# A change to a kernel

A Trainium2 kernel in raw Bass. Each change is traced through the code before it is run; then its result is given, and at the end why.

## The inputs

From the reference program:

~~~python
D_MODEL = 1024
BATCH = 1
SEQ = 512
DEPTH = 1
NORM_EPS = 1e-6
NEG_INF = -1e30
TOP_BONUS = 1e9
NUM_BUCKETS = 32
T5_MAX_DISTANCE = 128
NSA_HEADS = 8
NSA_KV_GROUPS = 2
NSA_HEAD_DIM = 64
CMP_LEN = 32
CMP_STRIDE = 16
SEL_BLOCK = 64
SEL_TOPK = 16
WINDOW = 512
NSA_Q_BLOCK = 128
NSA_WIDTH = NSA_HEADS * NSA_HEAD_DIM
NSA_KV_WIDTH = NSA_KV_GROUPS * NSA_HEAD_DIM
N_NSA_BRANCH = 3
GLA_HEADS = 4
GLA_KEY_DIM = 64
GLA_VAL_DIM = 128
GLA_GATE_RANK = 16
GLA_GATE_TAU = 16.0
GLA_CHUNK = 64
MOBA_HEADS = 8
MOBA_HEAD_DIM = 64
MOBA_BLOCK = 256
MOBA_TOPK = 3
MOBA_Q_BLOCK = 32
MOBA_WIDTH = MOBA_HEADS * MOBA_HEAD_DIM
N_BRANCHES = 3
FFN_HIDDEN = ((8 * D_MODEL + 3 * 256 - 1) // (3 * 256)) * 256
D_IN = sum(SPLIT_SIZES)
kernel_name = 'hybrid_nsa_gla_moba_block'
_drawn_inputs = setup_inputs
def setup_inputs(seed: int = 0) -> dict:
    key = jax.random.key(seed)
    ks = jax.random.split(key, 22)
    L, dk = DEPTH, NSA_HEAD_DIM
    def nrm(k, shape, scale):
        return jax.random.normal(k, shape, jnp.float32) * scale
    return {
        'x': nrm(ks[0], (BATCH, SEQ, D_MODEL), 1.0),
        'rel_bias': nrm(ks[1], (NUM_BUCKETS, NSA_HEADS + MOBA_HEADS), 0.2),
        'norm_mix_pre': 1.0 + nrm(ks[2], (L, D_MODEL), 0.02),
        'norm_mix_post': 1.0 + nrm(ks[3], (L, D_MODEL), 0.02),
        'norm_ffn_pre': 1.0 + nrm(ks[4], (L, D_MODEL), 0.02),
        'norm_ffn_post': 1.0 + nrm(ks[5], (L, D_MODEL), 0.02),
        'w_in': nrm(ks[6], (L, D_MODEL, D_IN), D_MODEL ** -0.5),
        'nsa_pe_k': nrm(ks[7], (L, CMP_LEN, dk), 0.1),
        'nsa_pe_v': nrm(ks[8], (L, CMP_LEN, dk), 0.1),
        'nsa_cmp_k_w1': nrm(ks[9], (L, CMP_LEN * dk, dk), (CMP_LEN * dk) ** -0.5),
        'nsa_cmp_k_w2': nrm(ks[10], (L, dk, dk), dk ** -0.5),
        'nsa_cmp_v_w1': nrm(ks[11], (L, CMP_LEN * dk, dk), (CMP_LEN * dk) ** -0.5),
        'nsa_cmp_v_w2': nrm(ks[12], (L, dk, dk), dk ** -0.5),
        'gla_gate_w2': nrm(ks[13], (L, GLA_GATE_RANK, GLA_HEADS * GLA_KEY_DIM), GLA_GATE_RANK ** -0.5),
        'gla_gate_b': nrm(ks[14], (L, GLA_HEADS * GLA_KEY_DIM), 0.1),
        'gla_norm': 1.0 + nrm(ks[15], (L, GLA_VAL_DIM), 0.02),
        'w_branch_a': nrm(ks[16], (L, NSA_WIDTH, D_MODEL), NSA_WIDTH ** -0.5),
        'w_branch_b': nrm(ks[17], (L, GLA_HEADS * GLA_VAL_DIM, D_MODEL), (GLA_HEADS * GLA_VAL_DIM) ** -0.5),
        'w_branch_c': nrm(ks[18], (L, MOBA_WIDTH, D_MODEL), MOBA_WIDTH ** -0.5),
        'w_out': nrm(ks[19], (L, D_MODEL, D_MODEL), D_MODEL ** -0.5),
        'w_ffn_in': nrm(ks[20], (L, D_MODEL, 2 * FFN_HIDDEN), D_MODEL ** -0.5),
        'w_ffn_out': nrm(ks[21], (L, FFN_HIDDEN, D_MODEL), FFN_HIDDEN ** -0.5),
    }
def setup_inputs(seed=0):
    import zlib
    import numpy as np
    out = dict(_drawn_inputs(seed))
    spreads = {}
    factors = {'norm_mix_post': 3.635,
     'norm_ffn_pre': 3.462,
     'norm_ffn_post': 16.234,
     'nsa_pe_k': 34.768,
     'gla_norm': 3.809,
     'rel_bias': 2.716,
     'nsa_pe_v': 4.48}
    for name, (base, spread) in spreads.items():
        noise = np.random.default_rng([zlib.crc32(name.encode()), seed]).standard_normal(out[name].shape)
        drawn = base * np.exp(spread * noise) if base else spread * noise
        out[name] = jnp.asarray(drawn.astype(out[name].dtype))
    for name, factor in factors.items():
        out[name] = (out[name] * factor).astype(out[name].dtype)
    return out
~~~

## The kernel

This version passes the check below. Parts that the changes do not touch are left out, as marked.

~~~python
from contextlib import ExitStack
import numpy as np
import concourse.bass as bass
from concourse import mybir
F32 = mybir.dt.float32
F32R = mybir.dt.float32r
BF16 = mybir.dt.bfloat16
U16 = mybir.dt.uint16
U8 = mybir.dt.uint8
ALU = mybir.AluOpType
ACT = mybir.ActivationFunctionType
AX = mybir.AxisListType
P = 128
SEQ, D = 512, 1024
NT = SEQ // P
KD = D // P
HID = 2816
NF = HID // P
EPS = 1e-6
MASKED = -1e30
CHUNK = 1024
RAW_SLOTS, SPLIT_SLOTS = 4, 2
A_Q, A_KC, A_VC, A_KS, A_VS, A_KW, A_VW, A_G = 0, 512, 640, 768, 896, 1024, 1152, 1280
B_Q, B_K, B_V, B_R, B_LR = 1304, 1560, 1816, 2328, 2840
C_Q, C_K, C_V, M_G = 2856, 3368, 3880, 4392
STRAIGHT = ([("agl", 0), ("bq", 0), ("bq", 1), ("bk", 0), ("bk", 1)]
# ... lines 27 to 30 left out
C_MERGE = len(STRAIGHT)
N_GATES = 3 * KD
C_GATE = C_MERGE
C_BR = C_GATE + N_GATES
C_OUT = C_BR + N_GATES // 2
C_FIN = C_OUT + 8
C_FOUT = C_FIN + 2 * NF
N_CHUNKS = C_FOUT + NF
# ... lines 39 to 46 stand in the diff
KX_PARTS = [(odd, g) for odd in range(2) for g in range(2)]
LEVELS = [64, 32, 16, 8, 4, 2, 1]
def single_bank_chunks():
    index = {}
    for c, (kind, j) in enumerate(STRAIGHT):
        if kind not in ("bv", "br", "nv", "cv"):
            index[c] = len(index)
    return index
# ... lines 55 to 61 stand in the diff
PASSES = [(br, n) for n in range(8) for br in ("s", "w")] + [("m", n) for n in range(8, N_HEADS)]
# ... lines 63 to 69 left out
FIRST_OF = {head_units(n)[0]: n for n in range(N_HEADS)}
# ... lines 71 to 77 stand in the diff
            return ctx.enter_context(nc.semaphore(name))
        bank = [ctx.enter_context(nc.psum_tensor(f"bank{i}", [P, 512], F32)) for i in range(8)]
        def at(kib, name, shape, dt=F32):
            return nc.alloc_sbuf_tensor_at(name, shape, dt, offset=int(SBUF_BASE + kib * 1024))
        hh = at(0, "h_hi", [P, KD, SEQ], F32R)
        hl = at(16, "h_lo", [P, KD, SEQ], F32R)
        raw = at(32, "w_raw", [P, RAW_SLOTS, CHUNK])
        wh = at(48, "w_hi", [P, SPLIT_SLOTS, CHUNK], F32R)
        wl = at(56, "w_lo", [P, SPLIT_SLOTS, CHUNK], F32R)
        small = at(64, "small", [P, S_END])
        ident = at(67, "ident", [P, P])
        tri = at(67.5, "tri", [P, P])
        lmask = at(106, "lmask", [P, 8, P], U16)
        gate = at(69, "gate", [P, NT, 24])
        stat = at(69.5, "stat", [P, 96])
        minus_half = at(69.875, "minus_half", [P, 4])
# ... lines 94 to 114 stand in the diff
        kxh = at(140, "kx_hi", [P, 2, 8, 68], F32R)
# ... lines 116 to 118 left out
        gv = at(164, "gv", [P, NT, 512])
        gr = at(172, "gr", [P, NT, 512])
# ... lines 121 to 152 left out
        xn = at(144, "xn", [P, 2, D])
        junk = at(152, "junk", [P, 512])
        junk_x = at(154, "junk_x", [P, D])
        wfpost = at(160, "wfpost", [P, D])
        act = at(72, "act", [P, NF, SEQ])
# ... lines 158 to 164 stand in the diff
        w_hi = sem("w_hi")
        w_lo_pool, w_lo_dve = sem("w_lo_pool"), sem("w_lo_dve")
# ... lines 167 to 175 stand in the diff
        tm_done = sem("tm_done")
        tm_free = [sem(f"tm_free{t}") for t in range(NT)]
        aux_done = sem("aux_done")
        aux_free = [sem("aux_free6"), sem("aux_free7")]
# ... lines 180 to 184 left out
        ot_full = sem("ot_full")
# ... lines 186 to 192 stand in the diff
        ck_swap = [sem("ck_swap0"), sem("ck_swap1")]
        band_in = [sem("band_in0"), sem("band_in1")]
        bias_far, s_full, s_max, s_exp = sem("bias_far"), sem("s_full"), sem("s_max"), sem("s_exp")
# ... lines 196 to 230 left out
        def aux_full(eng, name):
            eng.wait_ge(aux_done, AUX_AT[name] + 1)
        def aux_out(eng, name):
            eng.wait_ge(aux_free[AUX_AT[name] % 2], AUX_AT[name] // 2 + 1)
        def aux_bank(name):
            return bank[6 + AUX_AT[name] % 2]
# ... lines 237 to 242 left out
        def input_bank(k):
            return bank[(k + 4) % 8]
        def single_bank(c):
            return bank[4 + SINGLE[c] % 2]
        def slot_of(kind, j=0):
            return STRAIGHT.index((kind, j))
        def head_column(n):
            return 4 * (n % 2) + n // 2 if n < 8 else n
# ... lines 251 to 262 left out
        def stat_of(u, k):
            i = UNITS[u][2]
# ... lines 265 to 271 stand in the diff
            return bank[6 + f % 2]
# ... lines 273 to 289 left out
        def transposed_hi(sa, t):
            for half in range(2):
                sa.wait_ge(n_T, 2 * t + half + 1)
                sa.activation(hh[:, 4 * half:4 * half + 4, P * t:P * t + P],
# ... lines 294 to 300 stand in the diff
                    sa.activation(probs(u), probs(u), ACT.Exp, bias=stat_of(u, 0), scale=-1.0,
                                  accum_out=stat_of(u, 1)).then_inc(s_exp, 1)
                v = u - T_LAG
                if 0 <= v < len(UNITS):
# ... lines 305 to 308 left out
                    sa.activation(pth[v % 3][:, 0:n], bank[2 + v % 2][:, 0:n], ACT.Copy).then_inc(t_hi, 1)
# ... lines 310 to 323 left out
                if u % 4 == 1 and 0 <= u // 4 - 1 < N_GATES:
# ... lines 325 to 328 left out
                    sa.activation(gl_out[:, f % 2, :], gate_bank(f)[:, :], ACT.Copy).then_inc(gl_copied, 1)
                    hi(C_GATE + f + 2)
        def transposed_lo(ve, t):
            for half in range(2):
                ve.wait_ge(n_hi, 2 * t + half + 1)
                ve.tensor_tensor(hl[:, 4 * half:4 * half + 4, P * t:P * t + P],
                                 bank[4 * half + t][:, :].rearrange("p (k c) -> p k c", k=4),
# ... lines 336 to 345 stand in the diff
            ve.tensor_tensor(pcs[:, :, :], pcs[:, :, :], cst[:, 0, :].unsqueeze(2).broadcast_to([P, 32, 32]),
                             ALU.subtract).then_inc(cs_sub, 1)
            ve.wait_ge(cs_exp, 1)
            link(ve.tensor_reduce(cst[:, 1, :], pcs[:, :, :], AX.X, ALU.add))
            link(ve.tensor_scalar(cst[:, 1, :], cst[:, 1, :], 1e-20, None, ALU.max))
            link(ve.reciprocal(cst[:, 2, :], cst[:, 1, :]))
            ve.wait_ge(gate_ready, 1)
            link(ve.tensor_tensor(cst[:, 3, :].rearrange("p (t h) -> p t h", t=NT),
                                  cst[:, 2, :].rearrange("p (t h) -> p t h", t=NT),
                                  gate[:, :, :].rearrange("p t (h b) -> p t h b", b=3)[:, :, :, 0], ALU.mult))
            ve.tensor_tensor(pcs[:, :, :], pcs[:, :, :], cst[:, 3, :].unsqueeze(2).broadcast_to([P, 32, 32]),
# ... lines 357 to 363 stand in the diff
                    n = P * (UNITS[u][2] + 1)
# ... lines 365 to 367 left out
                    if u in FIRST_OF:
                        ve.wait_ge(bias_far, k + 1)
                        ve.wait_ge(band_in[k % 2], 16 * (k // 2 + 1))
                    ve.tensor_tensor_reduce(probs(u), score_bank(u)[:, 0:n], fullb[:, k % 2, 512 - n:512],
                                            -1.0, 3e38, ALU.add, ALU.min, stat_of(u, 0)).then_inc(s_max, 1)
# ... lines 373 to 389 left out
                if 0 <= v < len(UNITS):
                    n = P * (v % 4 + 1)
                    ve.wait_ge(t_hi, v + 1)
                    ve.tensor_tensor(ptl[v % 3][:, 0:n], bank[2 + v % 2][:, 0:n], pth[v % 3][:, 0:n].bitcast(F32),
                                     ALU.subtract).then_inc(t_lo, 1)
# ... lines 395 to 397 left out
                if n is not None:
                    part = head_rows(n)[0]
                    ve.wait_ge(head_part, n + 1)
                    ve.tensor_tensor(part, output_bank(n)[0:64, :], part, ALU.add).then_inc(head_sum, 1)
                if u % 4 == 2 and 0 <= u // 4 - 1 < N_GATES:
# ... lines 403 to 408 stand in the diff
                for h in range(8):
                    g, p = h // 4, h % 4
                    out = bank[6 + t // 2][:, 256 * (t % 2) + 32 * h:256 * (t % 2) + 32 * h + 32]
                    for r in range(2):
                        last = mm(out, aqs[:, 2 * p + g, P * t:P * t + P], ckc[:, r, 32 * g:32 * g + 32],
# ... lines 414 to 425 left out
        def attention_pe(te, mm, three):
# ... lines 427 to 432 left out
            for u in range(STEPS):
                if u < len(UNITS):
                    br, n, i = UNITS[u]
                    cols, m = slice(P * i, P * i + P), P * (i + 1)
# ... lines 437 to 471 left out
                if u < len(UNITS):
# ... lines 473 to 479 left out
                    for k in (2 * r, 2 * r + 1):
                        last = three(gate_bank(f)[:, :], wh[:, c % 2, k * P:k * P + P], wl[:, c % 2, k * P:k * P + P],
                                     hh[:, k, :], hl[:, k, :], k == 0, k == KD - 1)
                    if r == UNITS_PER_GATE - 1:
# ... lines 484 to 497 stand in the diff
                sp.dma_start(gl_in[:, f % 4, :], gate_dram[f, :, :]).then_inc(gl_read[f % 4], 16)
            def swap(dst, src, done):
# ... lines 500 to 511 stand in the diff
                        for g in range(2):
                            swap(ak[:, 2 * s + g, 1, :], ak[:, 2 * s + g, 0, :], ak_swap)
                if c == slot_of("nv") + 4:
                    for t in range(NT):
                        sp.wait_ge(tm_free[t], TM_USE["nv"])
# ... lines 517 to 523 stand in the diff
            single_out(sp, slot_of("ck", 2))
# ... lines 525 to 547 left out
            first = C_BR + RAW_SLOTS
# ... lines 549 to 564 left out
            first = C_OUT + RAW_SLOTS
            with sp.Fori(0, (N_CHUNKS - first) // RAW_SLOTS) as i:
                for j in range(RAW_SLOTS):
                    c = first + j
                    sp.wait_ge(w_lo_dve, i * RAW_SLOTS + (c - RAW_SLOTS + 1 - C_MERGE))
                    sp.dma_start(raw[:, c % RAW_SLOTS, :],
                                 wpack[bass.ds(i * RAW_SLOTS + c, 1), :, :].rearrange("o p n -> (o p) n")
                                 ).then_inc(w_in[c % RAW_SLOTS], 16)
            for c in range(first + (N_CHUNKS - first) // RAW_SLOTS * RAW_SLOTS, N_CHUNKS):
                fetch(c)
            sp.dma_start(wfpost[:, :], rows_d[2, :, :]).then_inc(wfpost_in, 16)
            for t in range(NT):
                sp.wait_ge(out_ready, t + 1)
                sp.dma_start(out_d[0, t * P:(t + 1) * P, :], x1[:, t, :]).then_inc(stored, 16)
            sp.wait_ge(stored, 16 * NT)
        @block.gpsimd
        def _(pool):
# ... lines 582 to 595 stand in the diff
                landed(pool, s, c // RAW_SLOTS)
                pool.wait_ge(w_hi, c + 1)
                pool.tensor_tensor(wl[:, b, 0:n], raw[:, s, 0:n], wh[:, b, 0:n].bitcast(F32),
                                   ALU.subtract).then_inc(w_lo_pool, 1)
            def scale(u):
                n = P * (UNITS[u][2] + 1)
                pool.wait_ge(s_rcp, u // 4 + 1)
                pool.tensor_tensor(probs(u), probs(u), stat_of(u, 2).broadcast_to([P, n]), ALU.mult).then_inc(s_prob, 1)
            def head_low(n):
                part, hi_, lo_ = head_rows(n)
                pool.wait_ge(head_hi, n + 1)
                pool.tensor_tensor(lo_, part, hi_.bitcast(F32), ALU.subtract).then_inc(head_lo, 1)
            lo(0)
            lo(1)
            for c in range(C_MERGE):
                if c + 2 < C_MERGE:
                    lo(c + 2)
                k = c - slot_of("w1k")
                if 0 <= k < NT:
                    pool.wait_ge(o_ms, k + 1)
                    pool.tensor_tensor(stat[:, 32 + 4 * k:36 + 4 * k], stat[:, 16 + 4 * k:20 + 4 * k],
                                       minus_half[:, 0:4], ALU.pow).then_inc(o_rstd, 1)
# ... lines 618 to 629 left out
            def x_power(t):
                pool.wait_ge(x_ms, t + 1)
                pool.tensor_tensor(stat[:, 24 + t:25 + t], stat[:, 20 + t:21 + t], minus_half[:, 0:1],
                                   ALU.pow).then_inc(x_rstd, 1)
# ... lines 634 to 640 left out
            for t in range(NT):
                pool.wait_ge(z_ms, t + 1)
                pool.tensor_tensor(stat[:, 40 + t:41 + t], stat[:, 36 + t:37 + t], minus_half[:, 0:1],
# ... lines 644 to 650 stand in the diff
                n = WIDTH.get(STRAIGHT[c][0], CHUNK) if c < C_MERGE else CHUNK
                landed(sa, s, c // RAW_SLOTS)
# ... lines 653 to 685 stand in the diff
            for c in range(C_MERGE):
                kind, j = STRAIGHT[c]
                hi(c + 2)
                ps = single_bank(c) if c in SINGLE else None
# ... lines 690 to 692 left out
                if kind == "agl":
                    sa.activation(gsq[32:56, :], ps[32:56, :], ACT.Exp, scale=-1.0)
                    sa.activation(gsq[0:16, :], ps[0:16, :], ACT.Copy).then_inc(done, 1)
                elif kind == "bq":
                    sa.activation(gq[:, 512 * j:512 * j + 512], ps[:, :], ACT.Copy, scale=0.125).then_inc(done, 1)
# ... lines 698 to 705 left out
                elif kind in ("ks", "kw", "aq", "cq", "ck"):
                    first, second, factor = stacked(kind, j)
# ... lines 708 to 749 left out
                if c == 14:
                    for k in range(2):
                        aux_full(sa, f"kd{k}")
                        sa.activation(gz[:, 512 * k:512 * k + 512], aux_bank(f"kd{k}")[:, :],
                                      ACT.Copy).then_inc(aux_free[AUX_AT[f"kd{k}"] % 2], 1)
                if 15 <= c < 19:
# ... lines 756 to 759 left out
                    sa.activation(gsq[:, :], aux_bank(f"o{t}")[:, :], ACT.Square).then_inc(o_sq, 1)
                if c == 19:
                    for t in range(NT):
                        sa.wait_ge(ot_full, t + 1)
                        sa.activation(obh[:, :, P * t:P * t + P], bank[t][:, :].rearrange("p (h c) -> p h c", h=4),
# ... lines 765 to 770 stand in the diff
                if c == CMP_BACK:
                    for k in range(2):
                        sa.wait_ge(cs_tr, k + 1)
                        sa.activation(pcT[:, 2 * k:2 * k + 2, :].rearrange("p a b -> p (a b)"), bank[6 + k][:, :],
                                      ACT.Copy).then_inc(cs_T, 1)
# ... lines 776 to 847 left out
            for t in range(NT):
                sa.wait_ge(z_full, t + 1)
                for half in range(2):
                    if t + half > 0:
                        sa.wait_ge(z_sq, 2 * t + half)
                    sa.activation(junk[:, :], bank[4 * half + t][:, :], ACT.Square,
                                  accum_out=stat[:, 56 + 2 * t + half:57 + 2 * t + half]).then_inc(z_sq, 1)
        @block.vector
        def _(ve):
            chain = [0]
            def link(ins):
# ... lines 859 to 885 stand in the diff
                                        in1=hh[:, k, :].bitcast(F32), op0=ALU.mult,
                                        op1=ALU.subtract).then_inc(h_lo, 1)
            def lo(c):
                b = c % SPLIT_SLOTS
# ... lines 890 to 895 stand in the diff
                n = 512 // s
                if l == 0:
                    ve.wait_ge(ls_ready, 1)
                    aux_out(ve, "bT1")
# ... lines 900 to 903 left out
                ve.tensor_tensor(z[:, :, 0, :], ref, b[:, :, 0, :], ALU.subtract).then_inc(e_ready, 1)
                ve.tensor_tensor(z[:, :, 1, :], b[:, :, 1, :], ref, ALU.subtract).then_inc(e_ready, 1)
# ... lines 906 to 928 left out
            for c in range(C_MERGE):
                kind, j = STRAIGHT[c]
                ps = single_bank(c) if c in SINGLE else None
# ... lines 932 to 1000 left out
                if 15 <= c < 19:
# ... lines 1002 to 1006 left out
                            ve.tensor_copy(state[:, :, :], ps_s).then_inc(aux_free[AUX_AT["s0"] % 2], 1)
# ... lines 1008 to 1024 left out
                    for h in range(4):
                        ins = ve.scalar_tensor_tensor(out=gr[:, t, P * h:P * h + P], in0=ps_o[:, P * h:P * h + P],
# ... lines 1027 to 1047 left out
                if c == 20:
# ... lines 1049 to 1053 left out
                    ve.tensor_tensor(ckc[0:64, 1, :], ps_c[0:64, 0:64], ckc[0:64, 0, :].bitcast(F32),
                                     ALU.subtract).then_inc(cmp_ready, 1)
# ... lines 1056 to 1059 left out
                if c == FIRST_MOBA:
                    compressed_scores(ve, link)
# ... lines 1062 to 1068 stand in the diff
            for s in range(N_GATES):
# ... lines 1070 to 1101 left out
            def residual(t):
                ve.wait_ge(y_rstd, t + 1)
                for half in range(2):
                    ins = ve.scalar_tensor_tensor(out=x1[:, t, 512 * half:512 * half + 512],
# ... lines 1106 to 1192 left out
        def _(te):
            mm = nc.tensor.matmul
            rows_done = [0]
            def other_rows(ins):
                rows_done[0] += 1
                ins.then_inc(pe_rows, 1)
                te.wait_ge(pe_rows, rows_done[0])
            def three(out, lh, ll, rh, rl, start, stop):
                mm(out, ll, rh, start=start, stop=False, skip_group_check=True)
                mm(out, lh, rl, start=False, stop=False, skip_group_check=True)
                return mm(out, lh, rh, start=False, stop=stop, skip_group_check=True)
            def feature_major(out, b, nk=KD, xh=hh, xl=hl, at_=0):
                for k in range(nk):
                    cols = slice(at_ + k * P, at_ + k * P + P)
# ... lines 1207 to 1237 stand in the diff
                    te.wait_ge(aux_free[n % 2], n // 2)
                else:
                    te.wait_ge(h_lo, 8)
            def level(l):
                for t in range(NT):
# ... lines 1243 to 1246 left out
                    for h in (0, 2, 1, 3):
# ... lines 1248 to 1250 left out
                        cols = slice(512 * p + P * t, 512 * p + P * t + P)
# ... lines 1252 to 1255 left out
            def token_major(c):
# ... lines 1257 to 1259 left out
                for t in range(NT):
# ... lines 1261 to 1263 left out
                    for k in range(nk):
                        cols = slice(k * width, k * width + width)
# ... lines 1266 to 1298 left out
            for c in range(C_MERGE):
# ... lines 1300 to 1373 left out
                if c == 20:
                    te.wait_ge(hid_ready, 1)
                    aux_free_for("cmp")
                    ps = aux_bank("cmp")
# ... lines 1378 to 1383 stand in the diff
                    compressed_transposes(te)
            attention_pe(te, mm, three)
# ... lines 1386 to 1402 left out
            for m in range(8):
# ... lines 1404 to 1410 left out
                for t in range(NT):
                    for k in range(2):
                        kk = 2 * q + k
                        cols = slice(512 * k, 512 * k + 512)
# ... lines 1415 to 1436 left out
            def down(k, t, start, stop):
                b, bw = k % 2, (C_FOUT + k) % 2
                for half in range(2):
                    cols = slice(512 * half, 512 * half + 512)
# ... lines 1441 to 1473 left out
            te.wait_ge(a_lo, NF)
# ... lines 1475 to 1492 stand in the diff
    return np.ascontiguousarray(np.stack(masks, 1).astype(np.uint16))
def pack_weights(a):
    w, out = a["w_in"][0], []
    packed = np.zeros((N_CHUNKS, P, CHUNK), np.float32)
# ... lines 1497 to 1499 left out
    cols = {"bq": (B_Q, P), "bk": (B_K, P), "kc": (A_KC, P), "vc": (A_VC, P), "ks": (A_KS, P), "kw": (A_KW, P),
            "cq": (C_Q, P), "ck": (C_K, P), }
    for kind, j in STRAIGHT:
# ... lines 1503 to 1505 left out
        elif kind in cols:
# ... lines 1507 to 1510 left out
        elif kind in ("bv", "br", "cv"):
            at = {"bv": B_V, "br": B_R, "cv": C_V}[kind]
            out.append(tiles(w[256 * j:256 * j + 256, at:at + 512]))
        elif kind == "nv":
            rows = w[512 * j:512 * j + 512]
# ... lines 1516 to 1523 left out
    for n in range(KD):
        for b, name in enumerate(("w_branch_a", "w_branch_b", "w_branch_c")):
            rows = a[name][0][:, P * n:P * n + P]
            if b == 0:
                rows = rows.reshape(2, 4, 64, P).transpose(1, 0, 2, 3).reshape(512, P)
# ... lines 1529 to 1542 left out
def pack_small(a):
    s = np.zeros((P, S_END), np.float32)
# ... lines 1545 to 1557 stand in the diff
    import concourse.bacc as bacc
    from concourse.bass_utils import run_bass_kernel_spmd
    a = {k: np.asarray(v) for k, v in inputs.items()}
# ... lines 1561 to 1567 stand in the diff
            for n, v in arrays.items()]
    args.append(nc.dram_tensor("x_out", (1, SEQ, D), F32, kind="ExternalOutput").ap())
    program(nc, *args)
    return run_bass_kernel_spmd(nc, [arrays], core_ids=[0]).results[0]["x_out"]
~~~

## The check

Each version is built for the chip and then run in the instruction-level simulator with its race detector on. The run must end, and the outputs must be finite and agree with the reference within bounds. A version can fail by a data race, a semaphore race, a deadlock, NaN or inf, wrong values, a read of memory that it has not written, or a refusal by the build. The simulator fills memory that was never written with NaN and refuses most reads of bytes that still belong to an earlier tile.

## Change 1, to the kernel above

~~~diff
--- before.py
+++ after.py
@@ -39,8 +39,14 @@
 WIDTH = {"agl": KD * 64}
 FIRST_MOBA = STRAIGHT.index(("cq", 0))
 CMP_BACK = FIRST_MOBA + 4
-S_GNORM, S_GB, S_W2, S_REL, S_PEK, S_PEV, S_CK2, S_CV2, S_PRE, S_END = 0, 1, 257, 513, 529, 561, 593, 657, 721, 729
-D0, D_TABLE = 544, 1056
+S_GNORM, S_GB, S_W2, S_FAR, S_PEK, S_PEV, S_CK2, S_CV2, S_PRE, S_END = 0, 1, 257, 513, 529, 561, 593, 657, 721, 729
+S_REL, S_BACK = S_CK2, S_CV2
+D_BACK, D_CMP, D_NEAR, N_CMP = 527, 1008, 384, 56
+def bucket_of(distance):
+    n = np.maximum(distance, 1).astype(np.float32)
+    large = 16 + (np.log(n / np.float32(16)) / np.float32(np.log(8.0)) * 16).astype(np.int32)
+    return np.where(distance < 16, distance, np.minimum(large, 31))
+BUCKET_FROM = [int(np.nonzero(bucket_of(np.arange(256)) == b)[0][0]) for b in range(16, 32)]
 GELU_1 = 2 * (2 / np.pi) ** 0.5
 GELU_3 = GELU_1 * 0.044715
 SBUF_BASE = 16512
@@ -55,7 +61,7 @@
 SINGLE = single_bank_chunks()
 TM_USE = {"bv": 0, "br": 1, "ot": 2, "nv": 3, "cv": 4}
 AUX = (["gates", "z0", "z1", "bT0", "bT1"] + [f"lv{l}_{t}" for l in range(8) for t in range(NT)]
-       + ["kd0", "kd1", "o0", "s0", "o1", "s1", "o2", "s2", "o3", "cmp"])
+       + ["kd0", "kd1", "o0", "s0", "o1", "s1", "o2", "s2", "o3", "cmp", "cbias"])
 AUX_AT = {name: i for i, name in enumerate(AUX)}
 TILE_ORDER = (3, 2, 1, 0)
 N_HEADS = 16
@@ -71,7 +77,7 @@
 LAST_OF = {head_units(n)[1]: n for n in range(N_HEADS)}
 UNITS_PER_GATE = len(UNITS) // N_GATES
 assert UNITS_PER_GATE * N_GATES == len(UNITS) and UNITS_PER_GATE == 4
-def program(nc, wpack, small_d, rows_d, onehot_d, mask_d, x_d, out_d):
+def program(nc, wpack, small_d, rows_d, mask_d, x_d, out_d):
     ctx = ExitStack()
     with ctx:
         def sem(name):
@@ -94,21 +100,20 @@
         gsq = at(70, "gsq", [P, 512])
         obh = at(72, "ob_hi", [P, 4, SEQ], F32R)
         obl = at(80, "ob_lo", [P, 4, SEQ], F32R)
-        band = at(88, "band", [P, 16, 256])
+        dist = at(88, "dist", [P, D_CMP])
+        near = at(92, "near", [P, D_NEAR])
+        cbt = at(93.5, "cbt", [2 * N_CMP, 4, P])
+        flip = at(95.5, "flip", [2 * N_CMP, 2 * N_CMP])
         fullb = at(104, "fullb", [P, 2, 512])
-        c31 = at(66.875, "c31", [P, 16])
         ghid = at(104, "ghid", [64, 6, P])
-        cmpb = at(108, "cmpb", [P, NT, 8, 32])
+        cmpb = at(108, "cmpb", [P, 4, 2 * N_CMP])
         gl_out = at(108, "gl_out", [P, 2, SEQ])
         gl_in = at(144, "gl_in", [P, 4, SEQ])
-        band_dram = nc.dram_tensor("bias_bands", (16, P, 256), F32, kind="Internal").ap()
+        near_dram = nc.dram_tensor("near_bias", (16, P, D_NEAR), F32, kind="Internal").ap()
+        dist_dram = nc.dram_tensor("distance_bias", (8, D_CMP), F32, kind="Internal").ap()
         ob_dram = nc.dram_tensor("gla_out", (2, P, 4 * SEQ), F32, kind="Internal").ap()
         gate_dram = nc.dram_tensor("gate_logits", (N_GATES, P, SEQ), F32, kind="Internal").ap()
         xs = at(112, "xs", [P, NT, D])
-        onehot = at(128, "onehot", [97, D_TABLE], BF16)
-        rel3 = at(136, "rel3", [97, 16], BF16)
-        relb = at(136.25, "relb", [96, 3, 16], BF16)
-        relr = at(136.5, "relr", [96, 2, 16])
         aqs = at(112, "aqs", [P, 8, SEQ], F32R)
         ak = at(128, "ak", [P, 4, 2, SEQ], F32R)
         av = at(144, "av", [P, NT, 4, P], F32R)
@@ -158,7 +163,7 @@
         ash = at(116, "as_hi", [P, 2, SEQ], F32R)
         asl = at(120, "as_lo", [P, 2, SEQ], F32R)
         silu = at(124, "silu", [P, 2, SEQ])
-        small_in, onehot_in, mask_in = sem("small_in"), sem("onehot_in"), sem("mask_in")
+        small_in, mask_in = sem("small_in"), sem("mask_in")
         x_in = [sem(f"x_in{t}") for t in range(NT)]
         xr_in, posts_in, wfpost_in, stored = sem("xr_in"), sem("posts_in"), sem("wfpost_in"), sem("stored")
         w_in = [sem(f"w_in{s}") for s in range(RAW_SLOTS)]
@@ -167,9 +172,9 @@
         w_used = sem("w_used")
         const_ready, zeros_ready = sem("const_ready"), sem("zeros_ready")
         dchain = sem("dchain")
-        rel_ready, table_full, table_out = sem("rel_ready"), sem("table_full"), sem("table_out")
+        dist_ready, near_ready, flip_ready = sem("dist_ready"), sem("near_ready"), sem("flip_ready")
+        dist_out, near_out, cbt_in = sem("dist_out"), sem("near_out"), sem("cbt_in")
         sq_act, ms_ready, rstd_ready, xn_ready = sem("sq_act"), sem("ms_ready"), sem("rstd_ready"), sem("xn_ready")
-        xn_act = sem("xn_act")
         xT_full, h_hi, h_lo = sem("xT_full"), sem("h_hi"), sem("h_lo")
         s_free = [sem("s_free4"), sem("s_free5")]
         s_hi = sem("s_hi")
@@ -186,7 +191,6 @@
         hid_u, hid_e, hid_ready, cmp_ready = sem("hid_u"), sem("hid_e"), sem("hid_ready"), sem("cmp_ready")
         cs_full, cs_sub, cs_exp, cs_prob, cs_tr, cs_T = (sem("cs_full"), sem("cs_sub"), sem("cs_exp"),
                                                          sem("cs_prob"), sem("cs_tr"), sem("cs_T"))
-        band_out, c31_ready = sem("band_out"), sem("c31_ready")
         ob_out, ob_back = sem("ob_out"), sem("ob_back")
         v_hi = sem("v_hi")
         ak_swap = sem("ak_swap")
@@ -265,7 +269,7 @@
             return ast[:, u // 4 % 3, k, i:i + 1]
         def far_bias(eng, n):
             h = head_column(n)
-            eng.tensor_copy(fullb[:, n % 2, 0:256], c31[:, h:h + 1].broadcast_to([P, 256])).then_inc(bias_far, 1)
+            eng.tensor_copy(fullb[:, n % 2, 0:256], small[:, S_FAR + h:S_FAR + h + 1].broadcast_to([P, 256])).then_inc(bias_far, 1)
         def score_bank(u):
             return bank[u % 2]
         def gate_bank(f):
@@ -294,7 +298,7 @@
                               bank[4 * half + t][:, :].rearrange("p (k c) -> p k c", k=4),
                               ACT.Copy).then_inc(n_hi, 1)
         def attention_act(sa, hi):
-            sa.wait_ge(band_out, 16)
+            sa.wait_ge(near_out, 16)
             for u in range(STEPS):
                 if u < len(UNITS):
                     sa.wait_ge(s_max, u + 1)
@@ -336,10 +340,12 @@
                                  hh[:, 4 * half:4 * half + 4, P * t:P * t + P].bitcast(F32),
                                  ALU.subtract).then_inc(n_lo, 1)
         def compressed_scores(ve, link):
+            aux_out(ve, "cbias")
+            by_head = cmpb[:, :, :].rearrange("p q (a r) -> p (q a) r", a=2)
             for t in range(NT):
                 ve.wait_ge(cs_full, t // 2 + 1)
                 ins = ve.tensor_tensor(pcs[:, 8 * t:8 * t + 8, :], bank[6 + t // 2][:, 256 * (t % 2):256 * (t % 2) + 256]
-                                       .rearrange("p (h n) -> p h n", h=8), cmpb[:, t, :, :], ALU.add)
+                                       .rearrange("p (h n) -> p h n", h=8), by_head[:, :, 24 - 8 * t:56 - 8 * t], ALU.add)
                 link(ins)
             link(ve.tensor_reduce(cst[:, 0, :], pcs[:, :, :], AX.X, ALU.max))
             link(ve.tensor_scalar(cst[:, 0, :], cst[:, 0, :], -1e29, None, ALU.max))
@@ -357,7 +363,7 @@
                              ALU.mult).then_inc(cs_prob, 1)
         def attention_dve(ve, link, lo):
             ve.wait_ge(ob_out, 32)
-            ve.wait_ge(band_out, 16)
+            ve.wait_ge(near_out, 16)
             for u in range(STEPS):
                 if u < len(UNITS):
                     k = UNITS[u][1]
@@ -403,6 +409,7 @@
                     lo(C_GATE + u // 4 + 1)
         def compressed_scores_pe(te, mm):
             te.wait_ge(cmp_ready, 9)
+            aux_out(te, "cbias")
             single_out(te, slot_of("aq", 3))
             single_out(te, slot_of("aq", 2))
             for t in range(NT):
@@ -484,14 +491,15 @@
                         last.then_inc(w_used, 1)
         @block.sync
         def _(sp):
-            sp.dma_start(small[:, :], small_d[:, :]).then_inc(small_in, 16)
             for t in range(NT):
                 sp.dma_start(xs[:, t, :], x_d[t * P:(t + 1) * P, :]).then_inc(x_in[t], 16)
+            sp.dma_start(small[:, :], small_d[:, :]).then_inc(small_in, 16)
             def fetch(c):
                 if c >= RAW_SLOTS:
                     sp.wait_ge(w_hi, c - RAW_SLOTS + 1)
                     lo_split(sp, c - RAW_SLOTS)
-                sp.dma_start(raw[:, c % RAW_SLOTS, :], wpack[c, :, :]).then_inc(w_in[c % RAW_SLOTS], 16)
+                n = WIDTH.get(STRAIGHT[c][0], CHUNK) if c < C_MERGE else CHUNK
+                sp.dma_start(raw[:, c % RAW_SLOTS, 0:n], wpack[c, :, 0:n]).then_inc(w_in[c % RAW_SLOTS], 16)
             def load_logits(f):
                 if f >= 4:
                     sp.wait_ge(d_sig, f - 3)
@@ -500,12 +508,21 @@
                 sp.dma_start(dst[64:128].bitcast(F32), src[0:64].bitcast(F32)).then_inc(done, 16)
                 sp.dma_start(dst[0:64].bitcast(F32), src[64:128].bitcast(F32)).then_inc(done, 16)
             def near_bias(n):
-                sp.dma_start(fullb[:, n % 2, 256:512], band_dram[head_column(n), :, :]).then_inc(band_in[n % 2], 16)
+                skewed = bass.AP(near_dram.tensor, head_column(n) * P * D_NEAR + P - 1, [[D_NEAR - 1, P], [1, 256]])
+                sp.dma_start(fullb[:, n % 2, 256:512], skewed).then_inc(band_in[n % 2], 16)
             for c in range(C_GATE + RAW_SLOTS):
-                if c == RAW_SLOTS:
-                    sp.wait_ge(table_out, 10)
-                    sp.dma_start(band_dram.rearrange("h p c -> p h c"), band[:, :, :]).then_inc(band_out, 16)
                 fetch(c)
+                if c == 8:
+                    sp.wait_ge(dist_ready, 18)
+                    sp.dma_start(dist_dram[:, :], dist[64:72, :]).then_inc(dist_out, 16)
+                if c == 10:
+                    sp.wait_ge(near_ready, 18)
+                    sp.dma_start(near_dram, near[64:80, :].unsqueeze(1).broadcast_to([16, P, D_NEAR])).then_inc(near_out, 16)
+                if c == 12:
+                    sp.wait_ge(dist_out, 16)
+                    for a in range(2):
+                        rows = bass.AP(dist_dram.tensor, a * D_CMP, [[16, N_CMP], [2 * D_CMP, 4], [1, P]])
+                        sp.dma_start(cbt[N_CMP * (1 - a):N_CMP * (2 - a), :, :], rows).then_inc(cbt_in, 16)
                 for s, kind in enumerate(("ks", "kw")):
                     if c == slot_of(kind) + 6:
                         single_out(sp, slot_of(kind))
@@ -517,7 +534,7 @@
                     sp.dma_start(ob_dram[0, :, :], obh[:, :, :].rearrange("p k n -> p (k n)").bitcast(F32)).then_inc(ob_out, 16)
                     sp.dma_start(ob_dram[1, :, :], obl[:, :, :].rearrange("p k n -> p (k n)").bitcast(F32)).then_inc(ob_out, 16)
             sp.wait_ge(cmp_ready, 9)
-            sp.wait_ge(band_out, 16)
+            sp.wait_ge(near_out, 16)
             near_bias(0)
             near_bias(1)
             single_out(sp, slot_of("ck", 3))
@@ -582,14 +599,20 @@
             pool.memset(ident[:, :], 0.0).then_inc(zeros_ready, 1)
             pool.memset(tri[:, :], 1.0 / 16).then_inc(zeros_ready, 1)
             pool.memset(minus_half[:, :], -0.5).then_inc(zeros_ready, 1)
-            pool.wait_ge(zeros_ready, 3)
+            pool.memset(flip[:, :], 0.0).then_inc(zeros_ready, 1)
+            pool.wait_ge(zeros_ready, 4)
             pool.affine_select(out=ident[:, :], in_=ident[:, :], compare_op=ALU.not_equal, fill=1.0, base=0,
                                pattern=[[-1, P]], channel_multiplier=1).then_inc(const_ready, 1)
             pool.affine_select(out=tri[:, :], in_=tri[:, :], compare_op=ALU.is_ge, fill=0.0, base=0,
                                pattern=[[1, P]], channel_multiplier=-1).then_inc(const_ready, 1)
             pool.memset(attnT[:, :, :, :], 0.0).then_inc(const_ready, 1)
-            pool.wait_ge(ms_ready, 1)
-            pool.tensor_tensor(stat[:, 4:8], stat[:, 0:4], minus_half[:, 0:4], ALU.pow).then_inc(rstd_ready, 1)
+            pool.wait_ge(const_ready, 3)
+            pool.affine_select(out=flip[:, :], in_=flip[:, :], compare_op=ALU.not_equal, fill=1.0, base=1 - 2 * N_CMP,
+                               pattern=[[1, 2 * N_CMP]], channel_multiplier=1).then_inc(flip_ready, 1)
+            pool.wait_ge(flip_ready, 1)
+            for t in range(NT):
+                pool.wait_ge(ms_ready, t + 1)
+                pool.tensor_tensor(stat[:, 4 + t:5 + t], stat[:, t:t + 1], minus_half[:, 0:1], ALU.pow).then_inc(rstd_ready, 1)
             def lo(c):
                 s, b = c % RAW_SLOTS, c % SPLIT_SLOTS
                 n = WIDTH.get(STRAIGHT[c][0], CHUNK)
@@ -644,7 +667,6 @@
                                    ALU.pow).then_inc(z_rstd, 1)
         @block.scalar
         def _(sa):
-            sa.dma_start(onehot[:, :].bitcast(U16), onehot_d[:, :]).then_inc(onehot_in, 16)
             sa.dma_start(lmask[:, :, :], mask_d[:, :, :]).then_inc(mask_in, 16)
             def hi(c):
                 s, b = c % RAW_SLOTS, c % SPLIT_SLOTS
@@ -653,33 +675,18 @@
                 if c >= SPLIT_SLOTS:
                     sa.wait_ge(w_used, c - SPLIT_SLOTS + 1)
                 sa.activation(wh[:, b, 0:n], raw[:, s, 0:n], ACT.Copy).then_inc(w_hi, 1)
-            for t in (2, 3):
+            for i, t in enumerate((1, 3)):
                 sa.wait_ge(x_in[t], 16)
-                if t == 3:
-                    sa.wait_ge(sq_act, 1)
-                sa.activation(gr[:, 0:2, :].rearrange("p a b -> p (a b)"), xs[:, t, :], ACT.Square,
+                sa.activation(gr[:, 2 * i:2 * i + 2, :].rearrange("p a b -> p (a b)"), xs[:, t, :], ACT.Square,
                               accum_out=stat[:, 12 + t:13 + t]).then_inc(sq_act, 1)
+            hi(0)
             sa.wait_ge(small_in, 16)
-            for i in range(10):
-                sa.wait_ge(table_full, i + 1)
-                ps = bank[i % 8]
-                if i < 2:
-                    for k in range(2):
-                        ins = sa.activation(cmpb[:, 2 * i + k].rearrange("p h n -> p n h"),
-                                            ps[:, 256 * k:256 * k + 256].rearrange("p (n h) -> p n h", h=8),
-                                            ACT.Copy)
-                else:
-                    ins = sa.activation(band[:, :, 32 * (i - 2):32 * (i - 1)].rearrange("p h c -> p c h"),
-                                        ps[:, :].rearrange("p (c h) -> p c h", h=16), ACT.Copy)
-                ins.then_inc(table_out, 1)
-            sa.wait_ge(rstd_ready, 1)
-            sa.activation(xs[:, 1, :], xs[:, 1, :], ACT.Copy, scale=stat[:, 5:6]).then_inc(xn_act, 1)
-            hi(0)
-            hi(1)
             for k in range(KD):
                 sa.wait_ge(xT_full, k + 1)
                 sa.activation(hh[:, k, :], input_bank(k)[:, :], ACT.Copy,
                               scale=small[:, S_PRE + k:S_PRE + k + 1]).then_inc(h_hi, 1)
+                if k == 1:
+                    hi(1)
             def prep_exp(l):
                 sa.wait_ge(e_ready, 2 * l + 2)
                 sa.activation(zz[:, l % 2, :], zz[:, l % 2, :], ACT.Exp).then_inc(ex_ready, 1)
@@ -765,6 +772,10 @@
                                       ACT.Copy, scale=small[:, S_GNORM:S_GNORM + 1]).then_inc(ot_hi, 1)
                     sa.wait_ge(hid_u, 1)
                     sa.activation(ghid[:, 3, :], ghid[:, 2, :], ACT.Exp, scale=-1.0).then_inc(hid_e, 1)
+                if c == 21:
+                    aux_full(sa, "cbias")
+                    sa.activation(cmpb[:, :, :], aux_bank("cbias")[:, 0:8 * N_CMP].rearrange("p (q a) -> p q a", q=4),
+                                  ACT.Copy).then_inc(aux_free[AUX_AT["cbias"] % 2], 1)
                 if c == FIRST_MOBA + 1:
                     sa.wait_ge(cs_sub, 1)
                     sa.activation(pcs[:, :, :], pcs[:, :, :], ACT.Exp).then_inc(cs_exp, 1)
@@ -859,27 +870,29 @@
                 chain[0] += 1
                 ins.then_inc(dchain, 1)
                 ve.wait_ge(dchain, chain[0])
+            def x_sum(t):
+                ve.wait_ge(x_in[t], 16)
+                link(ve.tensor_tensor_reduce(gv[:, t:t + 2, :].rearrange("p a b -> p (a b)"), xs[:, t, :],
+                                             xs[:, t, :], 1.0, 0.0, ALU.mult, ALU.add, stat[:, 12 + t:13 + t]))
+            def x_average(t):
+                if t % 2:
+                    ve.wait_ge(sq_act, t // 2 + 1)
+                ve.tensor_scalar(stat[:, t:t + 1], stat[:, 12 + t:13 + t], 1.0 / D, EPS, ALU.mult,
+                                 ALU.add).then_inc(ms_ready, 1)
+            def x_scale(t):
+                ve.wait_ge(rstd_ready, t + 1)
+                ve.tensor_scalar(xs[:, t, :], xs[:, t, :], stat[:, 4 + t:5 + t], None, ALU.mult).then_inc(xn_ready, 1)
+            x_sum(0)
+            x_average(0)
+            x_average(1)
+            x_scale(0)
+            x_sum(2)
+            x_average(2)
+            x_scale(1)
+            x_average(3)
+            x_scale(2)
+            x_scale(3)
             ve.wait_ge(small_in, 16)
-            rel = small[0:96, S_REL:S_REL + 16]
-            link(ve.tensor_copy(relb[:, 0, :], rel))
-            link(ve.tensor_tensor(relr[:, 0, :], rel, relb[:, 0, :], ALU.subtract))
-            link(ve.tensor_copy(relb[:, 1, :], relr[:, 0, :]))
-            link(ve.tensor_tensor(relr[:, 1, :], relr[:, 0, :], relb[:, 1, :], ALU.subtract))
-            link(ve.tensor_copy(relb[:, 2, :], relr[:, 1, :]))
-            for k in range(3):
-                ve.tensor_copy(rel3[32 * k:32 * k + 32, :], relb[32 * k:32 * k + 32, k, :]).then_inc(rel_ready, 1)
-            ve.memset(rel3[96:97, :], MASKED).then_inc(rel_ready, 1)
-            for t in range(2):
-                ve.wait_ge(x_in[t], 16)
-                link(ve.tensor_tensor_reduce(gv[:, 2 * t:2 * t + 2, :].rearrange("p a b -> p (a b)"), xs[:, t, :],
-                                             xs[:, t, :], 1.0, 0.0, ALU.mult, ALU.add, stat[:, 12 + t:13 + t]))
-            ve.wait_ge(sq_act, 2)
-            ve.tensor_scalar(stat[:, 0:4], stat[:, 12:16], 1.0 / D, EPS, ALU.mult, ALU.add).then_inc(ms_ready, 1)
-            ve.wait_ge(rstd_ready, 1)
-            for t in (0, 2, 3):
-                ve.tensor_scalar(xs[:, t, :], xs[:, t, :], stat[:, 4 + t:5 + t], None, ALU.mult).then_inc(xn_ready, 1)
-            ve.wait_ge(table_out, 10)
-            ve.tensor_copy(c31[:, :], band[:, :, 0]).then_inc(c31_ready, 1)
             for k in range(KD):
                 ve.wait_ge(h_hi, k + 1)
                 ve.scalar_tensor_tensor(out=hl[:, k, :], in0=input_bank(k)[:, :], scalar=small[:, S_PRE + k:S_PRE + k + 1],
@@ -890,6 +903,22 @@
                 ve.wait_ge(w_hi, c + 1)
                 ve.tensor_tensor(wl[:, b, :], raw[:, c % RAW_SLOTS, :], wh[:, b, :].bitcast(F32),
                                  ALU.subtract).then_inc(w_lo_dve, 1)
+            def distance_bias():
+                ve.memset(dist[64:72, 0:D_BACK], MASKED).then_inc(dist_ready, 1)
+                ve.tensor_copy(dist[64:72, D_BACK:D_BACK + 16], small[64:72, S_REL:S_REL + 16]).then_inc(dist_ready, 1)
+                for b, (first, end) in enumerate(zip(BUCKET_FROM, BUCKET_FROM[1:] + [D_CMP - D_BACK])):
+                    ve.tensor_copy(dist[64:72, D_BACK + first:D_BACK + end],
+                                   small[64:72, S_REL + 16 + b:S_REL + 17 + b].broadcast_to([8, end - first])
+                                   ).then_inc(dist_ready, 1)
+            def near_bias():
+                ve.memset(near[64:80, 256:D_NEAR], MASKED).then_inc(near_ready, 1)
+                ve.tensor_copy(near[64:80, 240:256], small[64:80, S_BACK:S_BACK + 16]).then_inc(near_ready, 1)
+                for b, (first, end) in enumerate(zip(BUCKET_FROM, BUCKET_FROM[1:] + [256])):
+                    ve.tensor_copy(near[64:80, 256 - end:256 - first],
+                                   small[64:80, S_REL + 16 + b:S_REL + 17 + b].broadcast_to([16, end - first])
+                                   ).then_inc(near_ready, 1)
+            distance_bias()
+            near_bias()
             def gla_sub(l):
                 s = LEVELS[l]
                 z, b = level_view(zz[:, l % 2, :], s), level_view(bT[:, :], s)
@@ -1062,7 +1091,6 @@
                 if c + 2 >= C_MERGE:
                     lo(c + 2)
             ve.wait_ge(cmp_ready, 9)
-            ve.wait_ge(c31_ready, 1)
             far_bias(ve, 0)
             far_bias(ve, 1)
             attention_dve(ve, link, lo)
@@ -1207,31 +1235,13 @@
                     last = three(out, wh[:, b, cols], wl[:, b, cols], xh[:, k, :], xl[:, k, :],
                                  k == 0, k == nk - 1)
                 return last
-            te.wait_ge(small_in, 16)
-            te.wait_ge(onehot_in, 16)
-            te.wait_ge(rel_ready, 4)
-            for i in range(10):
-                if i >= 8:
-                    te.wait_ge(table_out, i - 7)
-                if i < 2:
-                    for k in range(64):
-                        t, n = 2 * i + k // 32, k % 32
-                        d = P * t - 16 * n - 31 + D0
-                        last = mm(bank[i][:, 8 * k:8 * k + 8], onehot[:, d:d + P], rel3[:, 0:8], start=True, stop=True)
-                else:
-                    for k in range(32):
-                        d = P - (32 * (i - 2) + k) + D0
-                        last = mm(bank[i % 8][:, 16 * k:16 * k + 16], onehot[:, d:d + P], rel3[:, :],
-                                  start=True, stop=True)
-                last.then_inc(table_full, 1)
             te.wait_ge(const_ready, 1)
-            te.wait_ge(xn_ready, 3)
-            te.wait_ge(xn_act, 1)
-            te.wait_ge(table_out, 10)
-            for k in range(KD):
-                for t in range(NT):
-                    last = te.transpose(input_bank(k)[:, t * P:t * P + P], xs[:, t, k * P:k * P + P], ident[:, :])
-                last.then_inc(xT_full, 1)
+            for t in range(NT):
+                te.wait_ge(xn_ready, t + 1)
+                for k in range(KD):
+                    ins = te.transpose(input_bank(k)[:, t * P:t * P + P], xs[:, t, k * P:k * P + P], ident[:, :])
+                    if t == NT - 1:
+                        ins.then_inc(xT_full, 1)
             def aux_free_for(name):
                 n = AUX_AT[name]
                 if n >= 2:
@@ -1378,6 +1388,14 @@
                     mm(ps[0:64, 0:64], small[0:64, S_CK2:S_CK2 + 64], ghid[:, 5, 0:64], start=True, stop=True)
                     mm(ps[0:64, 64:128], ghid[:, 5, 64:128], small[0:64, S_CV2:S_CV2 + 64], start=True,
                        stop=True).then_inc(aux_done, 1)
+                if c == 21:
+                    te.wait_ge(cbt_in, 32)
+                    te.wait_ge(flip_ready, 1)
+                    aux_free_for("cbias")
+                    for q in range(4):
+                        last = te.transpose(aux_bank("cbias")[:, 2 * N_CMP * q:2 * N_CMP * q + 2 * N_CMP],
+                                            cbt[:, q, :], flip[:, :])
+                    last.then_inc(aux_done, 1)
                 if c == FIRST_MOBA:
                     compressed_scores_pe(te, mm)
                 if c == CMP_BACK:
@@ -1475,18 +1493,6 @@
             for t in range(NT):
                 down(NF - 2, t, False, False)
                 down(NF - 1, t, False, True).then_inc(z_full, 1)
-def bucket_of(distance):
-    n = np.maximum(distance, 1).astype(np.float32)
-    large = 16 + (np.log(n / np.float32(16)) / np.float32(np.log(8.0)) * 16).astype(np.int32)
-    return np.where(distance < 16, distance, np.minimum(large, 31))
-def distance_onehot():
-    d = np.arange(D_TABLE) - D0
-    table = np.zeros((97, D_TABLE), np.uint16)
-    for k in range(3):
-        cols = np.nonzero(d >= 0)[0]
-        table[32 * k + bucket_of(d[cols]), cols] = 0x3F80
-    table[96, d < 0] = 0x3F80
-    return table
 def level_masks():
     j, i = np.arange(P)[:, None], np.arange(P)[None, :]
     masks = [(i // (2 * s) == j // (2 * s)) & (j // s % 2 == 0) & (i // s % 2 == 1) for s in LEVELS] + [i == j]
@@ -1545,13 +1551,14 @@
     s[:, S_GNORM] = a["gla_norm"][0]
     s[:, S_GB:S_GB + 256] = a["gla_gate_b"][0][None, :]
     s[0:16, S_W2:S_W2 + 256] = a["gla_gate_w2"][0]
-    for k in range(3):
-        s[32 * k:32 * k + 32, S_REL:S_REL + 16] = a["rel_bias"]
+    s[:, S_FAR:S_FAR + 16] = a["rel_bias"][31][None, :]
     for at, name in ((S_PEK, "nsa_pe_k"), (S_PEV, "nsa_pe_v")):
         pe = a[name][0].reshape(2, 8, 2, 64).transpose(2, 3, 1, 0).reshape(P, 8, 2)
         s[:, at:at + 32] = np.concatenate([pe, np.zeros((P, 8, 2), np.float32)], 2).reshape(P, 32)
     s[0:64, S_CK2:S_CK2 + 64] = a["nsa_cmp_k_w2"][0]
     s[0:64, S_CV2:S_CV2 + 64] = a["nsa_cmp_v_w2"][0]
+    s[64:80, S_REL:S_REL + 32] = a["rel_bias"].T
+    s[64:80, S_BACK:S_BACK + 16] = a["rel_bias"][15::-1].T
     s[:, S_PRE:S_PRE + KD] = a["norm_mix_pre"][0].reshape(KD, P).T
     return s
 def kernel(**inputs):
@@ -1561,7 +1568,7 @@
     rows = np.stack([np.broadcast_to(a[n][0], (P, D)) for n in
                      ("norm_mix_post", "norm_ffn_pre", "norm_ffn_post")])
     arrays = {"wpack": pack_weights(a), "small_params": pack_small(a), "norm_rows": np.ascontiguousarray(rows),
-              "distance_onehot": distance_onehot(), "level_masks": level_masks(),
+              "level_masks": level_masks(),
               "x_in": np.ascontiguousarray(a["x"][0])}
     nc = bacc.Bacc("TRN2", target_bir_lowering=False, num_devices=1)
     args = [nc.dram_tensor(n, v.shape, mybir.dt.from_np(v.dtype), kind="ExternalInput").ap()
~~~

### Trace

1. The hunks in order.
- Constants: `S_FAR` at 513, `S_REL`/`S_BACK` aliasing `S_CK2`/`S_CV2`, the `D_*` sizes, `BUCKET_FROM`. `AUX` gains `"cbias"`; `program` loses `onehot_d`.
- Buffers: `band`, `c31`, `onehot`, `rel*` go; `dist` (88), `near` (92), `cbt` (93.5), `flip` (95.5) come; `cmpb` becomes [P,4,112]; two DRAM scratch tensors are new.
- Semaphores: six new names replace seven.
- `far_bias` reads `small`; `band_out` waits become `near_out`; compressed scores read `by_head` after `aux_out`.
- Sync: `small` loads after x, fetches narrow to `WIDTH`, bias stores and loads appear at c 8, 10 and 12, and `near_bias` uses a skewed AP.
- Pool: `flip`, per-tile pow. ACT: squares of tiles 1 and 3, `hi(0)` early, `hi(1)` at k=1, a `cbias` copy at 21.
- DVE: per-tile norm, two table fills. PE: table matmuls go, transposes become t-outer, four flips at c=21. Packing follows.

2. Space. `dist` is 1008*4 = 4032 bytes, ending before 92 KiB; `near` is 1536, ending at 93.5; `cbt` is 2048, ending at 95.5; `flip` is 448. All lie in the old `band` range 88–104. Could unseen code reuse that range before c=21? In the old code the only waits on `band_out`, whose name the diff deletes everywhere, were those before attention. A tenant before those waits that nothing else ordered behind the old store would have raced with it. New last readers: `dist` finishes before `cbt_in`, `cbt` and `flip` finish with the `cbias` transposes, and `near` is covered by `near_out`. ACT and DVE see `cbias` complete before attention. The range is likely free.

3. `small` columns. CK2 occupies rows 0–63, columns 593–656; `s[64:80, S_REL:S_REL + 32]` takes rows 64–79, columns 593–624. BACK takes rows 64–79, columns 657–672, and CV2 only rows 0–63. No overlap, and the PE reads `small[0:64, ...]`. FAR fits 513–528.

4. Norm chain. DVE runs sum 0, average 0, average 1 (waits `sq_act` 1, tile 1's square), scale 0 (waits `rstd_ready` 1), sum 2, average 2, scale 1, average 3 (`sq_act` 2), scales 2 and 3. `ms_ready` counts 1..4 in tile order, and Pool answers with `rstd_ready` 1..4. No cycle: scale 0 needs only average 0. Each `x_sum` is linked before its column is read. ACT's read of `xs[1]` and `xs[3]` precedes the in-place scale through `sq_act`. Scratch halves are disjoint: `gv` 0:2 and 2:4, `gr` 0:2 and 2:4.

5. Transposes. PE waits `xn_ready` t+1 for t=0..3 and writes 128-column quarters of all eight banks. `xT_full` rises only at t=3, k=0..7, so ACT's read of `input_bank(k)` follows that bank's last write, while PE is in other banks. The PSUM page states that matmuls complete in issue order and that four 128×128 transposes packed into one bank, all with `psum_accumulate_flags=0x1`, are fine because nothing accumulates, so interleaving the banks loses nothing.

6. Removed waits on `small_in`. PE no longer waits itself. Its first projection needs `h_lo`, and DVE raises that after its own `small_in` wait. Pool formerly inherited the load from `ms_ready`; now `lo(1)` needs `w_hi` 2, which ACT issues inside the k loop, after its `small_in` wait. Both orders survive.

7. `hi(1)` at k=1: does PE need it sooner? The transposes use no weights, so `xT_full` 2 arrives regardless. `w_hi` still counts 0 then 1. The `agl` fetch moves 512 columns, and `hi` and Pool's `lo` read exactly `n` = 512. This closes.

8. Distance table. Column 527+d holds distance d. Memset covers 0–526, the copy 527–542, and buckets 543–1007 (first 16, last end 481). Bucket 31 begins near 113, so every `BUCKET_FROM` lookup below 256 exists. Increments are 1+1+16 = 18, matching `dist_ready` 18; `near` likewise.

9. Near table. `near` column is 255-d: BACK puts bucket 15 at 240 and 0 at 255; buckets go to 256-end..256-first; 256–383 are masked. The skew offset 127 + 383p + c equals row p, column 127-p+c, range 0..382. So d = 128+p-c. The old matmul used `d = P - c` shifted by p: identical. The broadcast is on the source, which the DMA page permits.

10. Compressed bias. `cbt[56(1-a)+r, q, i]` = dist[2q+a, 16r+i], largest column 880+127 = 1007. `flip` has ones at p+m = 111. The Trainium skill, on the TensorE page, gives a transpose as `in.T @ identity`, so out[i,m] = cbt[111-m,q,i]; m = 56a+r' gives r = 55-r'. The slice `24 - 8 * t:56 - 8 * t` gives column 16(31+8t-n)+i, hence d = 128t-16n-31+i, the old formula. For t=0 the slice ends at 56; for t=3 it starts at 0. Correct, if the antidiagonal operand is applied as that product.

11. Aux ring. 5+32 = 37 names precede `kd0`, so `cmp` is 46 (bank 6) and `cbias` 47 (bank 7). PE waits `aux_free[1]` at 23, the count for odd indices 1..45. ACT waits `aux_done` 48 and frees to 24; `aux_out` waits 24 on PE and DVE. Thus PE cannot write score bank 7 under ACT's read, and DVE sees `cmpb`. The free of `o3` is left out.

12. Deadlock over c=8, 10, 12. DVE fills both tables right after `h_lo`, with no need for later weights. `cbt_in` 32 requires both loads in full. The exact position of `FIRST_MOBA` depends on left-out lines; `aq` precedes it, and the sections' widths put it near 25, beyond 21.

13. DRAM order. `cbt` loads follow `dist_out` 16; skewed reads follow `near_out` 16. Pool's `flip` memset is covered by `zeros_ready` 4, and PE waits `flip_ready` 1.

14. No fault is established. The riskiest new access is the flipped read of `cbt`, closed by `te.wait_ge(cbt_in, 32)` and the index algebra of step 10. What remains is how the antidiagonal operand of `transpose` is handled and the left-out lines. The forecast is a pass.

Verdict before the run: it passes the check (chance of passing: 84 in 100).

### Result

The version passed the check. It also gave the right result on a Trainium2 chip.

## Why change 1 passed

A near version failed with a data race:

~~~text
RaceCondition: Serialization hazard (Pool instruction with Q7 core 4 writing SBUF partitions 64-79 then Pool instruction with Q7 core 0 writing SBUF partitions 64-79): the earlier instruction is Pool instruction #19 and engine Pool is only synchronized with Pool instructions through #17 when the current instruction issues; two Q7 cores both reading, or both writing, the same 16 SBUF partitions at the same time can corrupt data and hang the Pool engine (seen on trn2 hardware). Make the Pool engine wait for the earlier instruction's completion before it issues the current one.
Earlier instruction:
[cut]
~~~

From that version to this one (the hunks that bear on the fault; 3 others are left out):

~~~diff
--- before.py
+++ after.py
@@ -616,25 +621,4 @@
                 pool.tensor_tensor(wl[:, b, 0:n], raw[:, s, 0:n], wh[:, b, 0:n].bitcast(F32),
                                    ALU.subtract).then_inc(w_lo_pool, 1)
-            def distance_bias():
-                pool.wait_ge(small_in, 16)
-                pool.memset(dist[64:72, 0:D_BACK], MASKED).then_inc(dist_ready, 1)
-                pool.tensor_copy(dist[64:72, D_BACK:D_BACK + 16], small[64:72, S_REL:S_REL + 16]).then_inc(dist_ready, 1)
-                for b, (first, end) in enumerate(zip(BUCKET_FROM, BUCKET_FROM[1:] + [D_CMP - D_BACK])):
-                    pool.tensor_copy(dist[64:72, D_BACK + first:D_BACK + end],
-                                     small[64:72, S_REL + 16 + b:S_REL + 17 + b].broadcast_to([8, end - first])
-                                     ).then_inc(dist_ready, 1)
-            def near_bias():
-                pool.memset(near[64:80, 256:D_NEAR], MASKED).then_inc(near_ready, 1)
-                pool.tensor_copy(near[64:80, 240:256], small[64:80, S_BACK:S_BACK + 16]).then_inc(near_ready, 1)
-                for b, (first, end) in enumerate(zip(BUCKET_FROM, BUCKET_FROM[1:] + [256])):
-                    pool.tensor_copy(near[64:80, 256 - end:256 - first],
-                                     small[64:80, S_REL + 16 + b:S_REL + 17 + b].broadcast_to([16, end - first])
-                                     ).then_inc(near_ready, 1)
-            def flipped_identity():
-                pool.memset(flip[:, :], 0.0).then_inc(zeros_ready, 1)
-                pool.wait_ge(zeros_ready, 4)
-                pool.affine_select(out=flip[:, :], in_=flip[:, :], compare_op=ALU.not_equal, fill=1.0,
-                                   base=1 - 2 * N_CMP, pattern=[[1, 2 * N_CMP]],
-                                   channel_multiplier=1).then_inc(flip_ready, 1)
             def scale(u):
                 n = P * (UNITS[u][2] + 1)
@@ -650,10 +634,4 @@
                 if c + 2 < C_MERGE:
                     lo(c + 2)
-                if c == 1:
-                    distance_bias()
-                if c == 2:
-                    near_bias()
-                if c == 3:
-                    flipped_identity()
                 k = c - slot_of("w1k")
                 if 0 <= k < NT:
@@ -926,4 +904,20 @@
                 ve.tensor_tensor(wl[:, b, :], raw[:, c % RAW_SLOTS, :], wh[:, b, :].bitcast(F32),
                                  ALU.subtract).then_inc(w_lo_dve, 1)
+            def distance_bias():
+                ve.memset(dist[64:72, 0:D_BACK], MASKED).then_inc(dist_ready, 1)
+                ve.tensor_copy(dist[64:72, D_BACK:D_BACK + 16], small[64:72, S_REL:S_REL + 16]).then_inc(dist_ready, 1)
+                for b, (first, end) in enumerate(zip(BUCKET_FROM, BUCKET_FROM[1:] + [D_CMP - D_BACK])):
+                    ve.tensor_copy(dist[64:72, D_BACK + first:D_BACK + end],
+                                   small[64:72, S_REL + 16 + b:S_REL + 17 + b].broadcast_to([8, end - first])
+                                   ).then_inc(dist_ready, 1)
+            def near_bias():
+                ve.memset(near[64:80, 256:D_NEAR], MASKED).then_inc(near_ready, 1)
+                ve.tensor_copy(near[64:80, 240:256], small[64:80, S_BACK:S_BACK + 16]).then_inc(near_ready, 1)
+                for b, (first, end) in enumerate(zip(BUCKET_FROM, BUCKET_FROM[1:] + [256])):
+                    ve.tensor_copy(near[64:80, 256 - end:256 - first],
+                                   small[64:80, S_REL + 16 + b:S_REL + 17 + b].broadcast_to([16, end - first])
+                                   ).then_inc(near_ready, 1)
+            distance_bias()
+            near_bias()
             def gla_sub(l):
                 s = LEVELS[l]
~~~

The place most likely to break is the fill of the two tables on partitions 64 to 79, where `dist[64:72, ...]` and `near[64:80, ...]` are written. Here those fills are on the Vector queue: `ve.memset(dist[64:72, 0:D_BACK], MASKED)` and the `ve.tensor_copy` lines after it.

In the near version the same fills were Pool instructions, called after `lo(c + 2)` at c = 1 and 2. The rule comes from the message: two Q7 cores must not both write, or both read, the same 16 partitions at the same time, and Pool must wait for the earlier instruction first. Cores count from the operand's start partition. A full-height write gives partitions 64-79 to core 4, while an operand starting at 64 gives them to core 0. The likely pair is `lo(3)` writing `wl` and then `pool.memset(dist[64:72, ...])`; the message is cut and names no operands. The GPSIMD page agrees that consecutive Pool instructions are no barrier between cores.

The Pool writes that this change adds or rewrites, to `flip` and `stat`, start at partition 0, so core 4 keeps partitions 64-79. Readers still wait on `dist_ready` 18 and `near_ready` 18. This version also ran correctly on the chip.

The trace in hindsight. Steps 8 to 11 carry the values: 1+1+16 = 18 increments, last column 1007, and `cbias` at index 47 with waits 23 and 24 all hold.

The trace never asked which engine may write operands that start at partition 64. It took the fills as Vector work and did not weigh the Pool core map, so the risk shown by the near version was not closed by name. Step 14 named the `cbt` read as riskiest instead.

The result settles step 14's doubt about `flip` as a transpose operand. It also bears out step 12's "near 25", a guess over left-out lines, only so far as the order works. Step 11's free of `o3` also rested on left-out lines.

To carry over. When small fills on a partition range not starting at 0 move to or from Pool, check the start partition of each Pool operand against its neighbours on that queue: a different start can give the same 16 partitions to another Q7 core, and where the two cores both read, or both write, those partitions, Pool needs a completion wait or an explicit drain between them.
